# Two transformer layers with latent attention, gated linear attention and routed experts

A Trainium2 kernel in raw Bass, and a series of changes to it. Each change is traced through the code, then its result is given.

The kernel drives five engine queues in one block and orders them by hand with counting semaphores. Projection products go through four PSUM banks `jb`, two per pair: the tensor queue issues a pair, and the scalar engine evacuates it and counts `s_evac`. In the gated linear attention each of eight heads runs two state passes and fourteen decay levels; gpsimd forms differences in `dlt`, the scalar engine exponentiates them into the halves of `E`, the vector engine multiplies into `X`, and the tensor engine forms the products in `LB`. Products of the next head are spread over 19 slots by `HEAD_SLOTS`, issued by `fill` and evacuated by `drain`. `merge(n)` normalises and gates a head's output into `ymla`, and a routed expert loop follows.

## The inputs

The reference program's inputs, by name, type and shape:

~~~text
x: float32 [1, 512, 1024]
mem: float32 [1, 256, 1024]
positions: int32 [1, 512]
g_pre_mix: float32 [1, 1024]
g_mem: float32 [1, 1024]
w_in: float32 [1, 1024, 2560]
w_mem_kv: float32 [1, 1024, 512]
conv_w: float32 [1, 3, 256]
g_attn_out: float32 [1, 512]
g_conv_out: float32 [1, 256]
g_xattn_out: float32 [1, 256]
w_out: float32 [1, 1024, 1024]
g_post_mix: float32 [1, 1024]
g_pre_mlp: float32 [1, 1024]
w_up: float32 [1, 1024, 4096]
w_down: float32 [1, 4096, 1024]
g_post_mlp: float32 [1, 1024]
c_2: float32 [1, 1024]
ctx_2: float32 [1, 256, 1024]
c_ctx_2: float32 [1024]
w_mod_2: float32 [1, 1024, 6144]
b_mod_2: float32 [1, 6144]
norm_mix_g_2: float32 [1, 1024]
w_in_2: float32 [1, 1024, 8256]
mla_q_norm_g_2: float32 [1, 768]
w_q_b_2: float32 [1, 768, 1536]
mla_kv_norm_g_2: float32 [1, 256]
w_kv_b_2: float32 [1, 256, 2048]
hg_lb_logits_2: float32 [2, 2, 1024]
hg_norm_g_2: float32 [1, 128]
w_out_2: float32 [1, 1024, 1024]
norm_ffn_g_2: float32 [1, 1024]
w_router_2: float32 [1, 1024, 32]
b_router_2: float32 [1, 32]
w_gate_up_2: float32 [1, 32, 1024, 2048]
b_gate_up_2: float32 [1, 32, 2048]
w_down_2: float32 [1, 32, 1024, 1024]
b_down_2: float32 [1, 32, 1024]
final_norm_g_2: float32 [1024]
~~~

## The kernel

This version passes the check below. Parts that the changes do not touch are left out, as marked.

~~~python
import numpy as np
import concourse.bass as bass
from concourse import mybir
from contextlib import ExitStack
P = 128
D = 1024
DC = D // P
T = 512
TT = T // P
M = 256
TA = T + M
AC = TA // P
DFF = 4096
HEADS1, DH1 = 8, 64
EPS = 1e-6
NEG = -1e30
SLOT = 2048
RING = 5
N_EXP, TOPK = 32, 4
N_BLOCKS = T * TOPK // P + N_EXP
N_ROWS = (N_BLOCKS + 1) * P
MT = 24
MC = 1024
LEVELS = 7
C_Q, C_KV, C_KR, C_HQ, C_ZF, C_ZB, C_V, C_G, C_P7, C_P8 = 0, 768, 1024, 1088, 2112, 3136, 4160, 5184, 6208, 7232
VECS = [("g_pre_mix", 8), ("g_mem", 8), ("conv_w", 6), ("g_attn_out", 4), ("g_conv_out", 2), ("g_xattn_out", 2),
# ... lines 27 to 29 left out
VEC_AT = {}
# ... lines 31 to 34 left out
N_VEC = _n
CONSTS = [("ident", P), ("ones", P), ("rot", P), ("band", T), ("levels", 15 * P // 4), ("reset", TA),
          ("inv_freq", 1), ("rot_sign", 1), ("axial_cos", T), ("axial_sin", T), ("tri", P), ("expert_no", N_EXP),
          ("block_no", N_BLOCKS), ("token_no", TT)]
CONST_AT = {}
# ... lines 40 to 43 left out
N_CONST = _n
def weight_tiles():
    out = []
    def cols(name, at, n, kc=DC, k0=0):
        out.append((name, k0, kc, [(at, n)], n))
# ... lines 49 to 75 left out
WT = weight_tiles()
NT = len(WT)
def build(nc, wt, xT, memT, ctxT, pos, vecs, consts, wr, br, wgu, bgu, wdn, bdn, out, hrows, tokof, yrows, blk_dram, dbg=None, stop=None):
    fp32, i32, u8 = mybir.dt.float32, mybir.dt.int32, mybir.dt.uint8
    ALU, ACT, AX = mybir.AluOpType, mybir.ActivationFunctionType, mybir.AxisListType
    F = ACT
    ctx = ExitStack()
    with ctx:
        def sb(name, cols, dt=fp32):
            return ctx.enter_context(nc.sbuf_tensor(name, [P, cols], dt))
        def sem(name):
            return ctx.enter_context(nc.semaphore(name))
        def v3(ap, n):
            return ap.rearrange("p (a b) -> p a b", a=n)
# ... lines 90 to 101 left out
        G = ctx.enter_context(nc.psum_tensor("product_banks", [P, 2048], fp32))
        jb = [G[:, 512 * i:512 * i + 512] for i in range(4)]
        S = ctx.enter_context(nc.psum_tensor("score_banks", [P, 1024], fp32))
        PT = ctx.enter_context(nc.psum_tensor("turn_bank", [P, 512], fp32))
        PO = ctx.enter_context(nc.psum_tensor("out_bank", [P, 512], fp32))
        LB = [S[:, 0:512], S[:, 512:1024]]
        def const(name):
            k = dict(CONSTS)[name]
            return cst[:, CONST_AT[name]:CONST_AT[name] + k]
        def vcol(name, i=0, n=1):
            return vec[:, VEC_AT[name] + i:VEC_AT[name] + i + n]
# ... lines 113 to 115 left out
            def __init__(self, at=0):
                self.at = at
            def take(self, cols, n=None):
                a = arena[:, self.at:self.at + cols]
                self.at += cols
                assert self.at <= 32000, self.at
                return v3(a, n) if n else a
        A = Area()
# ... lines 124 to 141 left out
        A = Area(mark_h)
        mix_out = A.take(DC * T, DC)
        ffn = A.take(DFF // P * T, DFF // P)
        A = Area()
# ... lines 146 to 149 left out
        A = Area(mark2)
# ... lines 151 to 159 left out
        A = Area(mark2)
# ... lines 161 to 171 left out
        E = A.take(2 * TA, 2)
        X = A.take(2 * T, 2)
# ... lines 174 to 179 left out
        A = Area(mark2)
        mout2 = A.take(DC * T, DC)
        mw = arena[:, 0:MT * MC].rearrange("p (a b) -> p a b", a=MT)
        A = Area(MT * MC)
# ... lines 184 to 313 left out
        def tile_ap(t):
            _, _, kc, _, n = WT[t]
            s = t % RING
            return v3(ring[:, s * SLOT:s * SLOT + kc * n], kc)
# ... lines 318 to 320 left out
        def next_tile():
            state["tile"] += 1
            return state["tile"] - 1
        def pair(stage, groups, evacs):
            pairs.append((groups, evacs))
            stages.setdefault(stage, [len(pairs) - 1, len(pairs)])[1] = len(pairs)
# ... lines 327 to 340 left out
        def token_pair(stage, t, src, tiles, wcols, n, dst):
            groups, evacs = [], []
            for i, j in enumerate(tiles):
                w = tile_ap(t)
                mm = [(t, src[:, k, P * j:P * j + P], wcols(w, k)) for k in range(WT[t][2])]
                groups.append([(mm, P, 0, n)])
                evacs.append((dst[i], F.Copy, 1.0, 0.0, P, n))
            pair(stage, groups, evacs)
        plain = lambda w, k: w[:, k, :]
        for i in range(10):
# ... lines 351 to 354 left out
            elif i < 6:
                for j in (0, 2):
                    token_pair("in1", t, h, [j, j + 1], plain, 256,
                               [v1[:, j, 256 * (i - 4):256 * (i - 3)], v1[:, j + 1, 256 * (i - 4):256 * (i - 3)]])
            else:
                to = (cb, cc, cu, qx)[i - 6]
                feature_pair("side1", [t], h, T, [to[:, 0, :], to[:, 1, :]])
# ... lines 362 to 401 left out
        def head_part(t, part, src, width):
            w = tile_ap(t)
            return [([(t, w[:, k, P * part:P * part + P], src[:, k, 0:width]) for k in range(DC)], P, 0, width)]
        def head_values(t, tiles):
            w = tile_ap(t)
            return [([(t, ha[:, k, P * j:P * j + P], w[:, k, 0:P]) for k in range(DC)], P, P * i, P) for i, j in enumerate(tiles)]
# ... lines 408 to 410 left out
            def to(dst, func=F.Copy, cols=T):
                return (dst, func, 1.0, 0.0, P, cols)
# ... lines 413 to 428 left out
        def products_in(n):
            return sum(len(mm) for parts in pairs[n][0] for mm, _, _, _ in parts)
        def filled(stage, weights, i):
            a, b = stages[stage]
            total = sum(products_in(n) for n in range(a, b))
            done = total * sum(weights[:i + 1]) // sum(weights)
            n, left = a, done
            while n < b and products_in(n) <= left:
                left -= products_in(n)
                n += 1
            return done, n
        UNIT8, UNIT16, UNIT32 = [1] * 8, [1] * 16, [1] * 32
        HEAD_SLOTS = [7, 1, 5, 1] + [1] * 14 + [2]
        NORMS = [("pre_mix", x, 8, T), ("mem", mem, 8, M), ("attn", yatt, 4, T), ("conv", yconv, 2, T),
                 ("xattn", yxa, 2, T), ("post_mix", mix_out, 8, T), ("pre_mlp", x, 8, T), ("post_mlp", mix_out, 8, T),
                 ("mix2", x, 8, T), ("ctx", cx, 8, M), ("qin", qin, 6, T), ("ckv_lat", ckv, 2, T),
                 ("ckv_ctx", ckv[:, :, T:TA], 2, M)]
        NORMS += [(f"head{n}", osb.unsqueeze(1), 1, T) for n in range(8)]
        NORMS += [("ffn2", x, 8, T), ("final", x, 8, T)]
        NI = {n[0]: i for i, n in enumerate(NORMS)}
        chunk0 = [sum(n[2] for n in NORMS[:i]) for i in range(len(NORMS))]
        UNITS = []
        for hd in range(HEADS1):
            r = slice(64 * (hd % 2), 64 * (hd % 2) + 64)
            for i in range(TT):
# ... lines 454 to 458 left out
        U_X = len(UNITS)
# ... lines 460 to 465 left out
        U_M = len(UNITS)
# ... lines 467 to 479 left out
        ROPES = [(q1[:, c, :], cosT, sinT, P) for c in range(4)] + [(k1[:, c, :], cosT, sinT, P) for c in range(4)]
        ac_, as_ = const("axial_cos"), const("axial_sin")
        ROPES += [(kr[0:64, 0:T], ac_[0:64, :], as_[0:64, :], 64)]
        for g in range(4):
            ROPES += [(qr[0:64, 2 * (g % 2) + m, :], ac_[0:64, :], as_[0:64, :], 64) for m in range(2)]
        level_half = [P >> (i + 1) for i in range(LEVELS)]
        SEQ = [[4, 5, 0, 1, 2, 3], [5, 4, 3, 2, 1, 0]]
        tab_i = tab.bitcast(i32)
        desti_u = desti.bitcast(mybir.dt.uint32)
        NORM_FINAL = 13
        block = ctx.enter_context(nc.Block())
        @block.sync
        def _(sp):
            sp.dma_start(cst[:, :], consts).then_inc(s_const, 16)
            sp.dma_start(vec[:, :], vecs).then_inc(s_const, 16)
            sp.dma_start(x, xT).then_inc(s_in, 16)
            for t in range(NT if stop != "x1" else 72):
                if t >= RING:
                    sp.wait_ge(s_pair, last_pair_of[t - RING] + 1)
# ... lines 499 to 501 left out
            if dbg is None:
# ... lines 503 to 508 left out
                sp.wait_ge(s_tab, 1)
                nb = sp.value_load(tab_i[0:1, N_BLOCKS:N_BLOCKS + 1], min_val=T * TOPK // P, max_val=N_BLOCKS)
                def load_expert(e, b):
                    if b is not None:
# ... lines 513 to 515 left out
                    for t in range(MT):
                        if b is not None:
                            sp.wait_ge(s_used, b * MT + (t + 1 - MT))
                        if t < 16:
                            k, hf = t % 8, t // 8
                            src = wgu[bass.ds(e, 1), P * k:P * k + P, MC * hf:MC * hf + MC]
                        else:
                            k = t - 16
                            src = wdn[bass.ds(e, 1), P * k:P * k + P, :]
                        sp.dma_start(mw[:, t, :], src.rearrange("a p n -> (a p) n")).then_inc(s_w[t], 16)
                load_expert(sp.value_load(tab_i[0:1, 0:1], min_val=0, max_val=N_EXP - 1), None)
                with sp.Fori(1, nb) as b:
                    load_expert(sp.value_load(tab_i[0:1, bass.ds(b, 1)], min_val=0, max_val=N_EXP - 1), b)
                sp.wait_ge(s_norm, NORM_FINAL)
                sp.dma_start(out, fin).then_inc(s_end, 16)
                sp.wait_ge(s_end, 16)
            if dbg is not None:
                sp.wait_ge(s_hg if stop == "hg" else s_res, 1 if stop == "x1" else 8 if stop == "hg" else 2)
                src = x if stop != "hg" else ymla
                sp.dma_start(dbg, src).then_inc(s_end, 16)
                sp.wait_ge(s_end, 16)
        @block.gpsimd
        def _(gp):
            gp.dma_start(ang.bitcast(i32), pos.partition_broadcast(P)).then_inc(s_pos, 16)
            gp.dma_start(mem, memT).then_inc(s_tok, 16)
            gp.memset(zeros, 0.0).then_inc(s_zero, 1)
            gp.wait_ge(s_zero, 1)
            gp.dma_start(tokof.rearrange("(p n) o -> p (n o)", p=P),
                         zeros.bitcast(i32)[:, 0:N_ROWS // P]).then_inc(s_yclear, 16)
            gp.wait_ge(s_res, 1)
            gp.dma_start(cx, ctxT).then_inc(s_tok, 16)
            for n in range(8):
                gp.wait_ge(s_ec, 2 * n + 2)
                for L in range(14):
                    hf, d = level_half[L % LEVELS], L // LEVELS
                    nb = T // (2 * hf)
                    if L >= 2:
                        gp.wait_ge(s_e, 14 * n + L - 1)
                    c3 = cum[:, d, 0:T].rearrange("p (b s) -> p b s", s=2 * hf)
                    ref = c3[:, :, hf - 1:hf] if d == 0 else c3[:, :, hf:hf + 1]
                    gp.tensor_tensor(dlt[:, L % 2, 0:T].rearrange("p (b s) -> p b s", s=2 * hf), c3,
                                     ref.broadcast_to([P, nb, 2 * hf]), ALU.subtract).then_inc(s_d, 1)
            if dbg is not None:
                return
            gp.wait_ge(s_hg, 8)
            gp.wait_ge(s_yclear, 16)
            gp.wait_ge(s_dest, 1)
            for i in range(TT):
                for k in range(TOPK):
                    j = TOPK * i + k
                    gp.indirect_dma_start(tokof, bass.IndirectOffsetOnAxis(desti_u[:, j:j + 1], 0),
                                          tokno.bitcast(i32)[:, i:i + 1], None).then_inc(s_scat, 16)
            gp.wait_ge(s_scat, 16 * TT * TOPK)
            gp.wait_ge(s_hst, 16 * TT)
            gp.wait_ge(s_tab, 1)
            nb = gp.value_load(tab_i[0:1, N_BLOCKS:N_BLOCKS + 1], min_val=T * TOPK // P, max_val=N_BLOCKS)
            gp.memset(held[0:1, :], 0.0).then_inc(s_held, 1)
            def hold_waits(n):
                gp.wait_ge(s_held, n)
                gp.tensor_tensor(held[0:1, :], zeros[0:1, 0:1], zeros[0:1, 0:1], ALU.add).then_inc(s_held, 1)
            def gather(row, count, holds=None):
                gp.dma_start(idx_in.bitcast(i32), tokof[bass.ds(row, P), :]).then_inc(s_tk, 16)
                gp.wait_ge(s_tk, count)
                if holds is not None:
                    hold_waits(holds)
                gp.indirect_dma_start(xg, None, hrows, bass.IndirectOffsetOnAxis(idx_in.bitcast(mybir.dt.uint32), 0)).then_inc(s_ga, 16)
            gather(0, 16)
            with gp.Fori(0, nb) as b:
                gp.wait_ge(s_brow, b * 32 + 32)
                gp.wait_ge(s_y, b + 1)
# ... lines 586 to 589 left out
                gather(b * P + P, b * 16 + 32, b * 2 + 2)
            gp.wait_ge(s_yst, nb * 16 + 32)
            for i in range(TT):
                for k in range(TOPK):
                    j = TOPK * i + k
                    if j == 0:
                        gp.wait_ge(s_used, nb * MT)
                        hold_waits(nb * 2 + 1)
                    if j >= 2:
                        gp.wait_ge(s_acc, j - 1)
# ... lines 600 to 602 left out
        def _(pe):
# ... lines 604 to 622 left out
            def products(stage):
                for _ in product_steps(stage):
                    pass
            class Filler:
                def __init__(self, stage, weights):
                    self.steps, self.stage, self.weights, self.done = product_steps(stage), stage, weights, 0
                def fill(self, i):
                    upto, _ = filled(self.stage, self.weights, i)
                    while self.done < upto:
                        next(self.steps)
                        self.done += 1
                    if i == len(self.weights) - 1:
                        next(self.steps, None)
            def norm(name):
                n = NI[name]
                _, _, nch, w = NORMS[n]
                for c in range(nch):
                    g = chunk0[n] + c
                    pe.wait_ge(s_sq, g + 1)
                    nc.tensor.matmul(PT[:, 0:w], ones, sq[:, g % 2, 0:w], start=(c == 0), stop=(c == nch - 1)).then_inc(s_mm, 1)
            def rope(r):
                buf, _, _, rows = ROPES[r]
                if r >= 2:
                    pe.wait_ge(s_rope, r - 1)
                pe.wait_ge(s_rot_in, 1)
                nc.tensor.matmul(LB[r % 2][0:rows, :], rot[0:rows, 0:rows], buf, start=True, stop=True).then_inc(s_rot, 1)
            def scores(u):
                U = UNITS[u]
                if u:
                    pe.wait_ge(s_exp, u)
                for grp in U["sc"]:
                    for i, (l, r, a, b) in enumerate(grp):
                        ins = nc.tensor.matmul(S[:, a:b], l, r, start=(i == 0), stop=(i == len(grp) - 1))
                ins.then_inc(s_sc, 1)
            def values(u):
                U = UNITS[u]
# ... lines 659 to 675 left out
            def attention(a, b, filler=None):
                scores(a)
                for u in range(a, b):
                    if u + 1 < b:
                        scores(u + 1)
                    if filler:
                        filler.fill(u - a)
                    values(u)
            pe.wait_ge(s_const, 32)
            norm("pre_mix")
            norm("mem")
            pe.wait_ge(s_norm, 1)
            products("in1")
# ... lines 689 to 701 left out
            pe.wait_ge(s_modr, 1)
            norm("attn")
            norm("conv")
            norm("xattn")
            pe.wait_ge(s_norm, 5)
            products("out1")
            norm("post_mix")
            norm("pre_mlp")
            pe.wait_ge(s_norm, 6)
            products("up")
            pe.wait_ge(s_ffn, 16)
            products("down")
            norm("post_mlp")
            if stop == "x1":
                return
            norm("mix2")
            norm("ctx")
            pe.wait_ge(s_norm, 8)
            products("in2")
            norm("qin")
            norm("ckv_lat")
            norm("ckv_ctx")
            pe.wait_ge(s_evac, stages["in2"][1])
            rope(8)
            pe.wait_ge(s_norm, 11)
            products("mla0")
            for g in range(4):
# ... lines 729 to 731 left out
                pe.wait_ge(s_rope, 11 + 2 * g)
                attention(U_M + 8 * g, U_M + 8 * g + 8, Filler(f"mla{g + 1}", UNIT8) if g < 3 else None)
            products("hg0")
            for n in range(8):
                m = n % 2
                filler = Filler(f"hg{n + 1}", HEAD_SLOTS) if n < 7 else None
                def fill(i):
                    if filler:
                        filler.fill(i)
                pe.wait_ge(s_evac, stages[f"hg{n}"][1])
                for d in range(2):
                    fill(2 * d)
                    pe.wait_ge(s_kd, 2 * n + d + 1)
                    for c in range(AC):
                        ins = nc.tensor.transpose(S[:, P * c:P * c + P], E[:, d, P * c:P * c + P], ident)
                    ins.then_inc(s_kt, 1)
                    fill(2 * d + 1)
                    pe.wait_ge(s_ktc, 2 * n + d + 1)
                    for j in range(5):
                        c = SEQ[d][j]
                        dst = PT[:, P * j:P * j + P] if j < 4 else LB[1][:, 256:384]
                        ins = nc.tensor.matmul(dst, kT[:, c, :], hv[:, c, P * m:P * m + P], start=True, stop=True)
                    ins.then_inc(s_ds, 1)
                    pe.wait_ge(s_st, 2 * n + d + 1)
                for L in range(15):
                    l = 15 * n + L
                    pe.wait_ge(s_x, l + 1)
                    if l >= 2:
                        pe.wait_ge(s_at, l - 1)
                    for c in range(TT):
                        cs_ = slice(P * c, P * c + P)
                        to = LB[L % 2][:, cs_]
                        if L < 14:
                            ins = nc.tensor.matmul(to, X[:, L % 2, cs_], X[:, L % 2, cs_], start=True, stop=True)
                        else:
                            nc.tensor.matmul(to, kk[:, 0, cs_], qq[:, cs_], start=True, stop=False)
                            ins = nc.tensor.matmul(to, kk[:, 1, cs_], qq[:, cs_], start=False, stop=True)
                    ins.then_inc(s_p, 1)
                    if L < 14:
                        fill(4 + L)
                pe.wait_ge(s_at, 15 * n + 15)
                for c in range(TT):
                    cs_ = slice(P * c, P * c + P)
                    nc.tensor.matmul(PO[:, cs_], St[:, 1 + c, :], qe[:, 0, cs_], start=True, stop=False)
                    nc.tensor.matmul(PO[:, cs_], St[:, 5 + 1 + (3 - c), :], qe[:, 1, cs_], start=False, stop=False)
                    ins = nc.tensor.matmul(PO[:, cs_], hv[:, c, P * m:P * m + P], At[:, cs_], start=False, stop=True)
                ins.then_inc(s_o, 1)
                fill(18)
                norm(f"head{n}")
            pe.wait_ge(s_hg, 8)
            products("out2")
            if dbg is not None:
                return
            norm("ffn2")
            pe.wait_ge(s_norm, 12)
            pe.wait_ge(s_route_w, 32)
            for i in range(TT):
                ts = slice(P * i, P * i + P)
                for c in range(DC):
                    nc.tensor.matmul(PO[:, N_EXP * i:N_EXP * i + N_EXP], h3[:, c, ts], wrs[:, c, :], start=(c == 0), stop=False)
                ins = nc.tensor.matmul(PO[:, N_EXP * i:N_EXP * i + N_EXP], ones[0:1, :], brs[0:1, :], start=False, stop=True)
# ... lines 793 to 808 left out
            pe.wait_ge(s_tab, 1)
            nb = pe.value_load(tab_i[0:1, N_BLOCKS:N_BLOCKS + 1], min_val=T * TOPK // P, max_val=N_BLOCKS)
            def turn(src, dst, signal):
                for c in range(4):
                    ins = nc.tensor.transpose(dst[:, P * c:P * c + P], src[:, P * c:P * c + P], ident)
                ins.then_inc(signal, 1)
# ... lines 815 to 817 left out
            turn(xg[:, 512:1024], PT, s_xtp)
            with pe.Fori(0, nb) as b:
                pe.wait_ge(s_xtc, b * 2 + 2)
                for hf in range(2):
# ... lines 822 to 831 left out
                for k in range(DC):
# ... lines 833 to 847 left out
                    ins.then_inc(s_used, 1)
            pe.wait_ge(s_y, nb + 1)
            for i in range(TT):
                pe.wait_ge(s_acc, TOPK * i + TOPK)
# ... lines 852 to 855 left out
                ins.then_inc(s_tT, 1)
            norm("final")
        @block.scalar
        def _(act):
            steps = [0]
            def link(ins):
                steps[0] += 1
                ins.then_inc(s_act, 1)
                act.wait_ge(s_act, steps[0])
            copied = [0]
            def evacuate(stage):
                evacuate_to(stages[stage][1])
            def evacuate_to(b):
                a, copied[0] = copied[0], b
                for n in range(a, b):
                    act.wait_ge(s_pair, n + 1)
                    for m, (dst, func, scale, bias, rows, cols) in enumerate(pairs[n][1]):
                        src = jb[2 * (n % 2) + m][0:rows, 0:cols]
                        if len(dst.shape) == 3:
                            src = v3(src, dst.shape[1])
                        ins = nc.scalar.activation(dst, src, func, bias=bias, scale=scale)
                    ins.then_inc(s_evac, 1)
            def norm_root(name):
                n = NI[name]
                w = NORMS[n][3]
                act.wait_ge(s_ms, n + 1)
                nc.scalar.activation(ms[:, 0:w], ms[:, 0:w], F.Sqrt).then_inc(s_rt, 1)
            def exps(u):
                U = UNITS[u]
                act.wait_ge(s_max, u + 1)
                src = masked[:, 0:U["nk"]] if U["mask"] is not None else S[:, 0:U["nk"]]
                scale = 1.0 if U["mask"] is not None else U["scale"]
                nc.scalar.activation(U["pr"][:, u % 2, 0:U["nk"]], src, F.Exp, bias=small[:, u % 2:u % 2 + 1], scale=scale,
                                     accum_out=small[:, 2 + u % 2:3 + u % 2]).then_inc(s_exp, 1)
            def attention(a, b, stage=None, weights=None):
                exps(a)
                for u in range(a, b):
                    U = UNITS[u]
# ... lines 894 to 905 left out
            for half in range(2):
                act.dma_start(yrows[:, 512 * half:512 * half + 512].rearrange("(p b) n -> p b n", p=P),
                              zeros.unsqueeze(1).broadcast_to([P, N_ROWS // P, 512])).then_inc(s_yst, 16)
            norm_root("pre_mix")
            norm_root("mem")
            act.wait_ge(s_ang, 1)
            nc.scalar.activation(sinT, trn, F.Sin).then_inc(s_sin, 1)
# ... lines 913 to 919 left out
            for n in ("attn", "conv", "xattn"):
                norm_root(n)
            evacuate("out1")
            norm_root("post_mix")
            norm_root("pre_mlp")
            evacuate("up")
            evacuate("down")
            norm_root("post_mlp")
            if stop == "x1":
                return
            norm_root("mix2")
            norm_root("ctx")
            evacuate("in2")
            for n in ("qin", "ckv_lat", "ckv_ctx"):
                norm_root(n)
            evacuate("mla0")
            for g in range(4):
                attention(U_M + 8 * g, U_M + 8 * g + 8, f"mla{g + 1}" if g < 3 else None, UNIT8)
            act.wait_ge(s_lb, 1)
            nc.scalar.activation(small[:, 96:128], small[:, 96:128], F.Exp).then_inc(s_lbe, 1)
            evacuate("hg0")
            for n in range(8):
                m = n % 2
                def drain(i):
                    if n < 7:
                        if i == 0 and n:
                            act.wait_ge(s_hg, n)
                        evacuate_to(filled(f"hg{n + 1}", HEAD_SLOTS, i)[1])
                link(nc.scalar.activation(E[:, 0, 0:T], hq[:, m, :], F.Sigmoid))
                nc.scalar.activation(E[:, 1, 0:T], hg[:, m, :], F.Sigmoid).then_inc(s_sil, 1)
                for d in range(2):
                    act.wait_ge(s_f, 2 * n + d + 1)
                    link(nc.scalar.activation(lnA, lnA, F.Ln))
                    z = zs[:, 2 * d + m, :]
                    nc.scalar.activation(z, z, F.Ln).then_inc(s_ln, 1)
                    act.wait_ge(s_cum, 2 * n + d + 1)
                    link(nc.scalar.activation(E[:, d, :], dlt[:, d, :], F.Exp, scale=-1.0))
                    link(nc.scalar.activation(X[:, d, :], cum[:, d, 0:T], F.Exp))
                    ends = v3(cum[:, d, :], AC)[:, :, P - 1 if d == 0 else 0]
                    nc.scalar.activation(el[:, d, :], ends, F.Exp).then_inc(s_ec, 1)
                    drain(2 * d)
                    act.wait_ge(s_kt, 2 * n + d + 1)
                    nc.scalar.activation(kT.rearrange("p a b -> p (a b)"), S[:, 0:TA], F.Copy).then_inc(s_ktc, 1)
                    drain(2 * d + 1)
                for L in range(14):
                    l = 14 * n + L
                    act.wait_ge(s_d, l + 1)
                    if L >= 2:
                        act.wait_ge(s_x, 15 * n + L - 1)
                    hf = level_half[L % LEVELS]
                    fwd = L < LEVELS
                    dv = dlt[:, L % 2, 0:T].rearrange("p (b s) -> p b s", s=2 * hf)
                    ev = E[:, L % 2, 0:T].rearrange("p (b s) -> p b s", s=2 * hf)
                    up, lo = slice(hf, 2 * hf), slice(0, hf)
                    qh, kh = (up, lo) if fwd else (lo, up)
                    link(nc.scalar.activation(ev[:, :, qh], dv[:, :, qh], F.Exp))
                    nc.scalar.activation(ev[:, :, kh], dv[:, :, kh], F.Exp, scale=-1.0).then_inc(s_e, 1)
                    if L:
                        drain(3 + L)
                drain(17)
                act.wait_ge(s_o, n + 1)
                nc.scalar.activation(osb, PO[:, :], F.Copy).then_inc(s_osb, 1)
                drain(18)
                norm_root(f"head{n}")
            evacuate("out2")
            if dbg is not None:
                return
            norm_root("ffn2")
            act.wait_ge(s_top, 1)
            for i in range(TT):
                ins = nc.scalar.activation(prob[:, 4 * i:4 * i + 4], top8[:, i, 0:4], F.Exp, bias=small[:, 144 + i:145 + i],
                                           accum_out=small[:, 148 + i:149 + i])
            ins.then_inc(s_tope, 1)
            for i in range(TT):
                act.wait_ge(s_hT, i + 1)
                nc.scalar.activation(hr[:, i, :], S[:, :], F.Copy).then_inc(s_hc, 1)
            act.wait_ge(s_tab, 1)
            nb = act.value_load(tab_i[0:1, N_BLOCKS:N_BLOCKS + 1], min_val=T * TOPK // P, max_val=N_BLOCKS)
            def copy_turned(n, src, at, signal_in, signal, dst):
                act.wait_ge(signal_in, n)
                d = dst.rearrange("p a b -> p (a b)")[:, 512 * at:512 * at + 512]
                nc.scalar.activation(d, src[:, :], F.Copy).then_inc(signal, 1)
            copy_turned(1, PT, 0, s_xtp, s_xtc, xTb)
            copy_turned(2, PT, 1, s_xtp, s_xtc, xTb)
            with act.Fori(0, nb) as b:
                act.wait_ge(s_glu, b * 2 + 1)
                nc.scalar.activation(sig, glu, F.Sigmoid, scale=1.702).then_inc(s_sig, 1)
# ... lines 1007 to 1014 left out
            for i in range(TT):
                act.wait_ge(s_tT, i + 1)
                nc.scalar.activation(yT[:, :, P * i:P * i + P], v3(S[:, :], DC), F.Copy).then_inc(s_tTc, 1)
            norm_root("final")
        @block.vector
        def _(dve):
            steps = [0]
            V = nc.vector
            def link(ins):
                steps[0] += 1
                ins.then_inc(s_vec, 1)
                dve.wait_ge(s_vec, steps[0])
            def norm_stats(name, dim=None):
                n = NI[name]
                _, src, nch, w = NORMS[n]
                for c in range(nch):
                    g = chunk0[n] + c
                    if g >= 2:
                        dve.wait_ge(s_mm, g - 1)
                    V.tensor_tensor(sq[:, g % 2, 0:w], src[:, c, 0:w], src[:, c, 0:w], ALU.mult).then_inc(s_sq, 1)
                dve.wait_ge(s_mm, chunk0[n] + nch)
                V.tensor_scalar(ms[:, 0:w], PT[:, 0:w], 1.0 / (P * nch), EPS, ALU.mult, ALU.add).then_inc(s_ms, 1)
                dve.wait_ge(s_rt, n + 1)
                link(V.reciprocal(rstd[:, 0:w], ms[:, 0:w]))
            def norm_apply(name, dst, gain):
                _, src, nch, w = NORMS[NI[name]]
                for c in range(nch):
                    ins = V.scalar_tensor_tensor(dst[:, c, 0:w], src[:, c, 0:w], gain(c), rstd[:, 0:w], ALU.mult, ALU.mult)
                ins.then_inc(s_norm, 1)
            def norm(name, dst, vname):
                norm_stats(name)
                norm_apply(name, dst, lambda c: vcol(vname, c))
            def rope(r):
                buf, co, si, rows = ROPES[r]
                dve.wait_ge(s_rot, r + 1)
                if r:
                    dve.wait_ge(s_rope, r)
                t = tmp2 if r >= 8 else ang
                link(V.tensor_tensor(t[0:rows, :], LB[r % 2][0:rows, :], si, ALU.mult))
                link(V.tensor_tensor(buf, buf, co, ALU.mult))
                V.tensor_tensor(buf, buf, t[0:rows, :], ALU.add).then_inc(s_rope, 1)
            def maxes(u):
                U = UNITS[u]
# ... lines 1058 to 1067 left out
            def attention(a, b):
                maxes(a)
                for u in range(a, b):
                    U = UNITS[u]
                    dve.wait_ge(s_exp, u + 1)
                    link(V.reciprocal(small[:, 4:5], small[:, 2 + u % 2:3 + u % 2]))
                    pr = U["pr"][:, u % 2, 0:U["nk"]]
                    V.tensor_scalar(pr, pr, small[:, 4:5], None, ALU.mult).then_inc(s_prob, 1)
                    if u + 1 < b:
                        maxes(u + 1)
# ... lines 1078 to 1092 left out
            PI = 3.1415925
# ... lines 1094 to 1125 left out
            def add_normed(name, gain):
                norm_stats(name)
                _, src, nch, w = NORMS[NI[name]]
                for c in range(nch):
                    link(V.scalar_tensor_tensor(src[:, c, :], src[:, c, :], gain(c), rstd[:, :], ALU.mult, ALU.mult))
                    link(V.tensor_tensor(x[:, c, :], x[:, c, :], src[:, c, :], ALU.add))
            add_normed("post_mix", lambda c: vcol("g_post_mix", c))
            norm("pre_mlp", h, "g_pre_mlp")
            for i in range(16):
                dve.wait_ge(s_evac, stages["up"][0] + i + 1)
# ... lines 1136 to 1145 left out
            def modulated(name, dst, j, shift, who):
                norm_stats(name)
                _, src, nch, w = NORMS[NI[name]]
                for c in range(nch):
                    link(V.scalar_tensor_tensor(dst[:, c, 0:w], src[:, c, 0:w], gm[:, j, c:c + 1], rstd[:, 0:w], ALU.mult, ALU.mult))
                    ins = V.tensor_scalar(dst[:, c, 0:w], dst[:, c, 0:w], modv[:, 8 * shift + c, who:who + 1], None, ALU.add)
                    if c < nch - 1:
                        link(ins)
                ins.then_inc(s_norm, 1)
# ... lines 1155 to 1157 left out
            dve.wait_ge(s_evac, stages["in2"][1])
            norm("qin", qin, "mla_q_norm_g_2")
            norm("ckv_lat", ckv, "mla_kv_norm_g_2")
            norm("ckv_ctx", ckv[:, :, T:TA], "mla_kv_norm_g_2")
            rope(8)
            for g in range(4):
# ... lines 1164 to 1171 left out
            link(V.tensor_tensor(lb, lbv[:, :, 0, :], lbv[:, :, 1, :], ALU.max))
            link(V.tensor_tensor(lbe[:, :, 0, :], lbv[:, :, 0, :], lb, ALU.subtract))
            V.tensor_tensor(lbe[:, :, 1, :], lbv[:, :, 1, :], lb, ALU.subtract).then_inc(s_lb, 1)
            dve.wait_ge(s_lbe, 1)
            link(V.tensor_tensor(olb, lbe[:, :, 0, :], lbe[:, :, 1, :], ALU.add))
            link(V.reciprocal(olb, olb))
            link(V.tensor_tensor(lb, lbe[:, :, 0, :], olb, ALU.mult))
            link(V.tensor_scalar(olb, lb, -1.0, 1.0, ALU.mult, ALU.add))
            def merge(n):
                m = n % 2
                dve.wait_ge(s_osb, n + 1)
                norm_stats(f"head{n}")
                link(V.scalar_tensor_tensor(osb, osb, vcol("hg_norm_g_2"), rstd[:, :], ALU.mult, ALU.mult))
                link(V.tensor_tensor(osb, osb, hg[:, m, :], ALU.mult))
                link(V.tensor_tensor(osb, osb, s8[:, m, :], ALU.mult))
                link(V.tensor_tensor(ymla[:, n, :], ymla[:, n, :], s7[:, m, :], ALU.mult))
                V.tensor_tensor(ymla[:, n, :], ymla[:, n, :], osb, ALU.add).then_inc(s_hg, 1)
            for n in range(8):
# ... lines 1190 to 1194 left out
                    for d in range(2):
# ... lines 1196 to 1201 left out
                        link(V.tensor_tensor(z, z, lnA, ALU.add))
                        cd = cum[:, d, :]
                        if d == 0:
                            link(V.tensor_tensor_scan(cd, const("reset"), z, 0.0, ALU.mult, ALU.add))
                        else:
                            link(V.tensor_tensor_scan(cd[:, ::-1], const("reset"), z[:, ::-1], 0.0, ALU.mult, ALU.add))
                        c3 = v3(cd, AC)
                        far = c3[:, :, P - 1:P] if d == 0 else c3[:, :, 0:1]
                        V.tensor_tensor(v3(dlt[:, d, :], AC), c3, far.broadcast_to([P, AC, P]), ALU.subtract).then_inc(s_cum, 1)
                        dve.wait_ge(s_ec, 2 * n + d + 1)
                        link(V.tensor_tensor(qe[:, d, :], qq, X[:, d, :], ALU.mult))
                        V.tensor_tensor(E[:, d, :], E[:, d, :], kk[:, d, :], ALU.mult).then_inc(s_kd, 1)
                        dve.wait_ge(s_ds, 2 * n + d + 1)
                        link(V.tensor_copy(St[:, 5 * d, :], PT[:, 0:P]))
                        for j in range(1, 5):
                            src = PT[:, P * j:P * j + P] if j < 4 else LB[1][:, 256:384]
                            c = SEQ[d][j]
                            ins = V.scalar_tensor_tensor(St[:, 5 * d + j, :], St[:, 5 * d + j - 1, :], el[:, d, c:c + 1], src,
                                                         ALU.mult, ALU.add)
                            if j < 4:
                                link(ins)
                        ins.then_inc(s_st, 1)
                    def views(a, hf):
                        return a.rearrange("p (b s) -> p b s", s=2 * hf)
                    def gather(L):
                        dve.wait_ge(s_p, 15 * n + L + 1)
                        if 15 * n + L:
                            dve.wait_ge(s_at, 15 * n + L)
                        mk = level_masks[:, L:L + 1, :].broadcast_to([P, TT, P])
                        V.copy_predicated(v3(At, TT), mk, v3(LB[L % 2], TT)).then_inc(s_at, 1)
                    for L in range(14):
                        dve.wait_ge(s_e, 14 * n + L + 1)
                        hf, d = level_half[L % LEVELS], L // LEVELS
                        up, lo = slice(hf, 2 * hf), slice(0, hf)
                        qh, kh = (up, lo) if d == 0 else (lo, up)
                        ev, xv = views(E[:, L % 2, 0:T], hf), views(X[:, L % 2, :], hf)
                        link(V.tensor_tensor(xv[:, :, qh], ev[:, :, qh], views(qq, hf)[:, :, qh], ALU.mult))
                        V.tensor_tensor(xv[:, :, kh], ev[:, :, kh], views(kk[:, d, 0:T], hf)[:, :, kh], ALU.mult).then_inc(s_x, 1)
                        if L >= 1:
                            gather(L - 1)
                    V.memset(small[:, 8:9], 0.0).then_inc(s_x, 1)
                    gather(13)
                    gather(14)
                    merge(n)
            dve.wait_ge(s_evac, stages["out2"][1])
            for c in range(DC):
                ins = V.scalar_tensor_tensor(x[:, c, :], mout2[:, c, :], modv[:, 16 + c, 0:1], x[:, c, :], ALU.mult, ALU.add)
                if c < DC - 1:
                    link(ins)
            ins.then_inc(s_res, 1)
            if dbg is not None:
                return
            dve.wait_ge(s_res, 2)
            modulated("ffn2", h3, 2, 3, 0)
            dve.wait_ge(s_lgp, 1)
            link(V.tensor_copy(lg, v3(PO[:, 0:TT * N_EXP], TT)))
# ... lines 1258 to 1262 left out
            hot3 = hot.rearrange("p (a e) -> p a e", e=N_EXP)
            en = const("expert_no").unsqueeze(1).broadcast_to([P, 16, N_EXP])
            i3 = idxf.rearrange("p a b -> p (a b)").unsqueeze(2).broadcast_to([P, 16, N_EXP])
            link(V.tensor_tensor(hot3, en, i3, ALU.is_equal))
            V.tensor_reduce(member, hot.rearrange("p (i k e) -> p i e k", i=TT, k=TOPK), AX.X, ALU.add).then_inc(s_mem, 1)
# ... lines 1268 to 1274 left out
            link(V.tensor_tensor_scan(block_end, ones[:, 0:N_EXP], blocks_of, 0.0, ALU.mult, ALU.add))
            link(V.tensor_tensor(first_row, block_end, blocks_of, ALU.subtract))
            link(V.tensor_scalar(first_row, first_row, float(P), None, ALU.mult))
            link(V.tensor_tensor(rank, v3(PO[:, 128:128 + TT * N_EXP], TT), first_row.unsqueeze(1).broadcast_to([P, TT, N_EXP]), ALU.add))
            for i in range(TT):
                a = hot2.rearrange("p (i k e) -> p i k e", i=TT, k=TOPK)[:, i]
                h_ = hot.rearrange("p (i k e) -> p i k e", i=TT, k=TOPK)[:, i]
                link(V.tensor_tensor(a, h_, rank[:, i:i + 1, :].broadcast_to([P, TOPK, N_EXP]), ALU.mult))
            link(V.tensor_reduce(destf, hot2.rearrange("p (a e) -> p a e", e=N_EXP), AX.X, ALU.add))
            link(V.tensor_copy(tokno.bitcast(i32), const("token_no")))
            V.tensor_copy(desti.bitcast(i32), destf).then_inc(s_dest, 1)
            cm = cmpb[0:1, :].rearrange("p (b e) -> p b e", e=N_EXP)
            link(V.tensor_tensor(cm, block_end[0:1, :].unsqueeze(1).broadcast_to([1, N_BLOCKS, N_EXP]),
                                 const("block_no")[0:1, :].unsqueeze(2).broadcast_to([1, N_BLOCKS, N_EXP]), ALU.is_le))
            link(V.tensor_reduce(block_expert[0:1, :], cm, AX.X, ALU.add))
            link(V.tensor_scalar(tab_i[0:1, 0:N_BLOCKS], block_expert[0:1, :], float(N_EXP - 1), None, ALU.min))
            V.tensor_copy(tab_i[0:1, N_BLOCKS:N_BLOCKS + 1], block_end[0:1, N_EXP - 1:N_EXP]).then_inc(s_tab, 1)
            dve.wait_ge(s_tab, 1)
            nb = dve.value_load(tab_i[0:1, N_BLOCKS:N_BLOCKS + 1], min_val=T * TOPK // P, max_val=N_BLOCKS)
            LOOP_STEPS = 5
            V.memset(small[:, 9:10], 0.0).then_inc(s_y, 1)
            with dve.Fori(0, nb) as b:
                done = [0]
                def step(ins):
                    done[0] += 1
                    ins.then_inc(s_vl, 1)
                    dve.wait_ge(s_vl, b * LOOP_STEPS + done[0])
# ... lines 1302 to 1334 left out
def constants():
    c = np.zeros((P, N_CONST), np.float32)
    def put(name, a):
        c[:, CONST_AT[name]:CONST_AT[name] + dict(CONSTS)[name]] = a
# ... lines 1339 to 1361 left out
    put("inv_freq", np.tile(inv.astype(np.float32), 4)[:, None])
    row, col = np.repeat(np.arange(T // 64), 64).astype(np.float32), np.tile(np.arange(64), T // 64).astype(np.float32)
    ax = np.float32(10000.0) ** (-np.arange(16, dtype=np.float32) / np.float32(16))
    a = np.concatenate([row[:, None] * ax, col[:, None] * ax], axis=1).T
    put("axial_cos", np.tile(np.cos(a), (4, 1)))
    put("axial_sin", np.tile(np.sin(a), (4, 1)))
# ... lines 1368 to 1373 left out
    def fm(a):
        a = np.asarray(a)
        return np.ascontiguousarray(a.T.reshape(-1, P, a.shape[0]).transpose(1, 0, 2))
# ... lines 1377 to 1396 left out
ORDER = ["wt", "xT", "memT", "ctxT", "pos", "vecs", "consts", "wr", "br", "wgu", "bgu", "wdn", "bdn"]
DEBUG = None
def kernel(**inputs):
# ... lines 1400 to 1403 left out
    args = [nc.dram_tensor(f"in_{k}", arrays[f"in_{k}"].shape, mybir.dt.from_np(arrays[f"in_{k}"].dtype),
                           kind="ExternalInput").ap() for k in ORDER]
    f32, i32 = mybir.dt.float32, mybir.dt.int32
    out = nc.dram_tensor("outT", (P, DC, T), f32, kind="ExternalOutput").ap()
    hrows = nc.dram_tensor("h_rows", (T, D), f32).ap()
    tokof = nc.dram_tensor("token_of_row", (N_ROWS, 1), i32).ap()
    yrows = nc.dram_tensor("y_rows", (N_ROWS, D), f32).ap()
    blk = nc.dram_tensor("block_table", (1, 64), i32).ap()
# ... lines 1412 to 1419 left out
~~~

## The check

Each version is built for the chip and then run in the instruction-level simulator with its race detector on. The run must end, and the outputs must be finite and agree with the reference within bounds. A version can fail by a data race (a PSUM bank conflict among them), a semaphore race, a deadlock, NaN or inf, wrong values, a read of memory that it has not written, or a refusal by the build. The simulator fills memory that was never written with NaN and refuses most reads of bytes that still belong to an earlier tile.

## Change 1, to the kernel above

~~~diff
--- before.py
+++ after.py
@@ -438,7 +438,7 @@
                 n += 1
             return done, n
         UNIT8, UNIT16, UNIT32 = [1] * 8, [1] * 16, [1] * 32
-        HEAD_SLOTS = [7, 1, 5, 1] + [1] * 14 + [2]
+        HEAD_SLOTS = [18, 4, 13, 2] + [2] * 14 + [5]
         NORMS = [("pre_mix", x, 8, T), ("mem", mem, 8, M), ("attn", yatt, 4, T), ("conv", yconv, 2, T),
                  ("xattn", yxa, 2, T), ("post_mix", mix_out, 8, T), ("pre_mlp", x, 8, T), ("post_mlp", mix_out, 8, T),
                  ("mix2", x, 8, T), ("ctx", cx, 8, M), ("qin", qin, 6, T), ("ckv_lat", ckv, 2, T),
@@ -741,6 +741,8 @@
                 pe.wait_ge(s_evac, stages[f"hg{n}"][1])
                 for d in range(2):
                     fill(2 * d)
+                    if d == 0 and n:
+                        norm(f"head{n - 1}")
                     pe.wait_ge(s_kd, 2 * n + d + 1)
                     for c in range(AC):
                         ins = nc.tensor.transpose(S[:, P * c:P * c + P], E[:, d, P * c:P * c + P], ident)
@@ -777,7 +779,7 @@
                     ins = nc.tensor.matmul(PO[:, cs_], hv[:, c, P * m:P * m + P], At[:, cs_], start=False, stop=True)
                 ins.then_inc(s_o, 1)
                 fill(18)
-                norm(f"head{n}")
+            norm("head7")
             pe.wait_ge(s_hg, 8)
             products("out2")
             if dbg is not None:
@@ -957,6 +959,8 @@
                     link(nc.scalar.activation(X[:, d, :], cum[:, d, 0:T], F.Exp))
                     ends = v3(cum[:, d, :], AC)[:, :, P - 1 if d == 0 else 0]
                     nc.scalar.activation(el[:, d, :], ends, F.Exp).then_inc(s_ec, 1)
+                    if d == 0 and n:
+                        norm_root(f"head{n - 1}")
                     drain(2 * d)
                     act.wait_ge(s_kt, 2 * n + d + 1)
                     nc.scalar.activation(kT.rearrange("p a b -> p (a b)"), S[:, 0:TA], F.Copy).then_inc(s_ktc, 1)
@@ -964,8 +968,6 @@
                 for L in range(14):
                     l = 14 * n + L
                     act.wait_ge(s_d, l + 1)
-                    if L >= 2:
-                        act.wait_ge(s_x, 15 * n + L - 1)
                     hf = level_half[L % LEVELS]
                     fwd = L < LEVELS
                     dv = dlt[:, L % 2, 0:T].rearrange("p (b s) -> p b s", s=2 * hf)
@@ -980,7 +982,7 @@
                 act.wait_ge(s_o, n + 1)
                 nc.scalar.activation(osb, PO[:, :], F.Copy).then_inc(s_osb, 1)
                 drain(18)
-                norm_root(f"head{n}")
+            norm_root("head7")
             evacuate("out2")
             if dbg is not None:
                 return
~~~

The change re-weights HEAD_SLOTS, moves each head's norm on the tensor queue and norm_root on the scalar queue into the next head, and drops a scalar wait on s_x, leaving merge(n) in place. Two things are to be checked: whether merge(n) can get s_mm and s_rt before the next head's s_f is needed, and whether each half of E is read before the scalar engine rewrites it.

At the end of head 0 `merge(0)` runs `norm_stats("head0")`, which waits for `s_mm` at 75 and then `s_rt` at 14. The tensor queue can supply the first in its head 1. The root stands in the scalar queue's head 1, behind its waits for `s_f` and `s_cum` at 3. The third `s_cum` increment is vector work of head 1, behind `merge(0)`. That circle is a deadlock at the end of head 0.

In head 0, level 2 of the scalar engine writes `E[:, 0]`, which the vector engine's level 0 reads. The scalar engine waits for `s_d` at 3, and gpsimd's third subtraction waited for `s_e` at 1, the scalar engine's own level 0. `drain(4)` between them waits only for a pair that ends in slot 4. A head consumes 112 products in runs of DC = 8: 32 for `hq`, `hg`, `s7`, `s8`, 32 for the `zs` gates, 48 for `hv`. Slot 4 goes from 112·37//70 = 59 to 62, with no multiple of 8.

So level 2 can overwrite the half before level 0 reads it. This data race precedes `merge(0)` on the vector queue, so it is met first.

Verdict: it fails with a data race.

Result: the version failed with a data race.

~~~text
RaceCondition: Single-core race (core 0)
READ(arena) without proper synchronization with prior op WRITE(arena) which is Activation instruction #482, but this READ is only synchronized with Activation instructions through #479.
Prior Instruction I-7274 : ACT Activation wait:S[level_difference]>=3 out=[dt.float32@arena_set+24848:[[32000, 128], [32, 16], [1, 16]]] in=[dt.float32@arena_set+23312:[[32000, 128], [32, 16], [1, 16]], 0, 1, 0] func=ActivationFunctionType.Exp  update:S[scalar_step]++1
Current Instruction I-9507 : DVE TensorTensor wait:S[level_exps]>=1 out=[dt.float32@arena_set+26432:[[32000, 128], [128, 4], [1, 64]]] in=[dt.float32@arena_set+24896:[[32000, 128], [128, 4], [1, 64]], dt.float32@arena_set+22848:[[32000, 128], [128, 4], [1, 64]]] op=AluOpType.mult  update:S[vector_step]++1
~~~

## Change 2, to the kernel above

~~~diff
--- before.py
+++ after.py
@@ -544,17 +544,6 @@
                          zeros.bitcast(i32)[:, 0:N_ROWS // P]).then_inc(s_yclear, 16)
             gp.wait_ge(s_res, 1)
             gp.dma_start(cx, ctxT).then_inc(s_tok, 16)
-            for n in range(8):
-                gp.wait_ge(s_ec, 2 * n + 2)
-                for L in range(14):
-                    hf, d = level_half[L % LEVELS], L // LEVELS
-                    nb = T // (2 * hf)
-                    if L >= 2:
-                        gp.wait_ge(s_e, 14 * n + L - 1)
-                    c3 = cum[:, d, 0:T].rearrange("p (b s) -> p b s", s=2 * hf)
-                    ref = c3[:, :, hf - 1:hf] if d == 0 else c3[:, :, hf:hf + 1]
-                    gp.tensor_tensor(dlt[:, L % 2, 0:T].rearrange("p (b s) -> p b s", s=2 * hf), c3,
-                                     ref.broadcast_to([P, nb, 2 * hf]), ALU.subtract).then_inc(s_d, 1)
             if dbg is not None:
                 return
             gp.wait_ge(s_hg, 8)
@@ -741,6 +730,8 @@
                 pe.wait_ge(s_evac, stages[f"hg{n}"][1])
                 for d in range(2):
                     fill(2 * d)
+                    if d == 0 and n:
+                        norm(f"head{n - 1}")
                     pe.wait_ge(s_kd, 2 * n + d + 1)
                     for c in range(AC):
                         ins = nc.tensor.transpose(S[:, P * c:P * c + P], E[:, d, P * c:P * c + P], ident)
@@ -777,7 +768,7 @@
                     ins = nc.tensor.matmul(PO[:, cs_], hv[:, c, P * m:P * m + P], At[:, cs_], start=False, stop=True)
                 ins.then_inc(s_o, 1)
                 fill(18)
-                norm(f"head{n}")
+            norm("head7")
             pe.wait_ge(s_hg, 8)
             products("out2")
             if dbg is not None:
@@ -957,6 +948,8 @@
                     link(nc.scalar.activation(X[:, d, :], cum[:, d, 0:T], F.Exp))
                     ends = v3(cum[:, d, :], AC)[:, :, P - 1 if d == 0 else 0]
                     nc.scalar.activation(el[:, d, :], ends, F.Exp).then_inc(s_ec, 1)
+                    if d == 0 and n:
+                        norm_root(f"head{n - 1}")
                     drain(2 * d)
                     act.wait_ge(s_kt, 2 * n + d + 1)
                     nc.scalar.activation(kT.rearrange("p a b -> p (a b)"), S[:, 0:TA], F.Copy).then_inc(s_ktc, 1)
@@ -964,8 +957,6 @@
                 for L in range(14):
                     l = 14 * n + L
                     act.wait_ge(s_d, l + 1)
-                    if L >= 2:
-                        act.wait_ge(s_x, 15 * n + L - 1)
                     hf = level_half[L % LEVELS]
                     fwd = L < LEVELS
                     dv = dlt[:, L % 2, 0:T].rearrange("p (b s) -> p b s", s=2 * hf)
@@ -980,7 +971,7 @@
                 act.wait_ge(s_o, n + 1)
                 nc.scalar.activation(osb, PO[:, :], F.Copy).then_inc(s_osb, 1)
                 drain(18)
-                norm_root(f"head{n}")
+            norm_root("head7")
             evacuate("out2")
             if dbg is not None:
                 return
@@ -1211,6 +1202,8 @@
                         dve.wait_ge(s_ec, 2 * n + d + 1)
                         link(V.tensor_tensor(qe[:, d, :], qq, X[:, d, :], ALU.mult))
                         V.tensor_tensor(E[:, d, :], E[:, d, :], kk[:, d, :], ALU.mult).then_inc(s_kd, 1)
+                        if d == 0 and n:
+                            merge(n - 1)
                         dve.wait_ge(s_ds, 2 * n + d + 1)
                         link(V.tensor_copy(St[:, 5 * d, :], PT[:, 0:P]))
                         for j in range(1, 5):
@@ -1223,13 +1216,25 @@
                         ins.then_inc(s_st, 1)
                     def views(a, hf):
                         return a.rearrange("p (b s) -> p b s", s=2 * hf)
+                    def difference(L):
+                        hf, d = level_half[L % LEVELS], L // LEVELS
+                        c3 = views(cum[:, d, 0:T], hf)
+                        ref = c3[:, :, hf - 1:hf] if d == 0 else c3[:, :, hf:hf + 1]
+                        nb = T // (2 * hf)
+                        V.tensor_tensor(views(dlt[:, L % 2, 0:T], hf), c3, ref.broadcast_to([P, nb, 2 * hf]),
+                                        ALU.subtract).then_inc(s_d, 1)
                     def gather(L):
                         dve.wait_ge(s_p, 15 * n + L + 1)
                         if 15 * n + L:
                             dve.wait_ge(s_at, 15 * n + L)
                         mk = level_masks[:, L:L + 1, :].broadcast_to([P, TT, P])
                         V.copy_predicated(v3(At, TT), mk, v3(LB[L % 2], TT)).then_inc(s_at, 1)
+                    difference(0)
                     for L in range(14):
+                        if L < 13:
+                            if L >= 1:
+                                pass
+                            difference(L + 1)
                         dve.wait_ge(s_e, 14 * n + L + 1)
                         hf, d = level_half[L % LEVELS], L // LEVELS
                         up, lo = slice(hf, 2 * hf), slice(0, hf)
@@ -1242,7 +1247,7 @@
                     V.memset(small[:, 8:9], 0.0).then_inc(s_x, 1)
                     gather(13)
                     gather(14)
-                    merge(n)
+            merge(7)
             dve.wait_ge(s_evac, stages["out2"][1])
             for c in range(DC):
                 ins = V.scalar_tensor_tensor(x[:, c, :], mout2[:, c, :], modv[:, 16 + c, 0:1], x[:, c, :], ALU.mult, ALU.add)
~~~

The change moves the level differences from gpsimd to the vector engine, delays each head's norm, norm_root and merge into the next head, and drops a scalar wait on s_x. Two things are to be checked: whether fill(0) can finish ahead of norm without an evacuation that waits on s_hg, and whether s_d now implies that the vector engine has read the half of E being rewritten.

A head consumes 112 products in runs of DC = 8: 32 for `hq`, `hg`, `s7` and `s8`, 32 for the two TA-wide gates in `zs`, 48 for six `hv` tiles. With weights summing to 30, `fill(0)` issues 112·7//30 = 26. `pe.wait_ge(s_evac, stages[f"hg{n}"][1])` has freed all four banks, and two pairs of two groups hold at least 32. So `fill(0)` needs no `drain(0)`, and `norm` follows it to give `merge(n - 1)` its `s_mm`.

The scalar engine rewrites `E[:, L % 2]` after `s_d` reaches 14n + L + 1, the count of `difference(L)`. From level 2 on, that call stands in vector iteration L − 1, behind both multiplies of level L − 2, the last readers of that half. The Trainium skill's PSUM page states that the VectorE queue is strict FIFO, so `s_d` comes after those reads.

From level 2 on, `difference(L)` itself overwrites `dlt[:, L % 2]` behind iteration L − 2's wait for `s_e` at 14n + L − 1, by which the scalar engine has read that half.

Verdict: it passes the check.

Result: the version passed the check.

## Change 3, to the kernel above

~~~diff
--- before.py
+++ after.py
@@ -438,7 +438,7 @@
                 n += 1
             return done, n
         UNIT8, UNIT16, UNIT32 = [1] * 8, [1] * 16, [1] * 32
-        HEAD_SLOTS = [7, 1, 5, 1] + [1] * 14 + [2]
+        HEAD_SLOTS = [9, 2, 7, 1] + [2] * 14 + [2]
         NORMS = [("pre_mix", x, 8, T), ("mem", mem, 8, M), ("attn", yatt, 4, T), ("conv", yconv, 2, T),
                  ("xattn", yxa, 2, T), ("post_mix", mix_out, 8, T), ("pre_mlp", x, 8, T), ("post_mlp", mix_out, 8, T),
                  ("mix2", x, 8, T), ("ctx", cx, 8, M), ("qin", qin, 6, T), ("ckv_lat", ckv, 2, T),
@@ -741,6 +741,8 @@
                 pe.wait_ge(s_evac, stages[f"hg{n}"][1])
                 for d in range(2):
                     fill(2 * d)
+                    if d == 0 and n:
+                        norm(f"head{n - 1}")
                     pe.wait_ge(s_kd, 2 * n + d + 1)
                     for c in range(AC):
                         ins = nc.tensor.transpose(S[:, P * c:P * c + P], E[:, d, P * c:P * c + P], ident)
@@ -777,7 +779,7 @@
                     ins = nc.tensor.matmul(PO[:, cs_], hv[:, c, P * m:P * m + P], At[:, cs_], start=False, stop=True)
                 ins.then_inc(s_o, 1)
                 fill(18)
-                norm(f"head{n}")
+            norm("head7")
             pe.wait_ge(s_hg, 8)
             products("out2")
             if dbg is not None:
@@ -957,6 +959,8 @@
                     link(nc.scalar.activation(X[:, d, :], cum[:, d, 0:T], F.Exp))
                     ends = v3(cum[:, d, :], AC)[:, :, P - 1 if d == 0 else 0]
                     nc.scalar.activation(el[:, d, :], ends, F.Exp).then_inc(s_ec, 1)
+                    if d == 0 and n:
+                        norm_root(f"head{n - 1}")
                     drain(2 * d)
                     act.wait_ge(s_kt, 2 * n + d + 1)
                     nc.scalar.activation(kT.rearrange("p a b -> p (a b)"), S[:, 0:TA], F.Copy).then_inc(s_ktc, 1)
@@ -980,7 +984,7 @@
                 act.wait_ge(s_o, n + 1)
                 nc.scalar.activation(osb, PO[:, :], F.Copy).then_inc(s_osb, 1)
                 drain(18)
-                norm_root(f"head{n}")
+            norm_root("head7")
             evacuate("out2")
             if dbg is not None:
                 return
@@ -1211,6 +1215,8 @@
                         dve.wait_ge(s_ec, 2 * n + d + 1)
                         link(V.tensor_tensor(qe[:, d, :], qq, X[:, d, :], ALU.mult))
                         V.tensor_tensor(E[:, d, :], E[:, d, :], kk[:, d, :], ALU.mult).then_inc(s_kd, 1)
+                        if d == 0 and n:
+                            merge(n - 1)
                         dve.wait_ge(s_ds, 2 * n + d + 1)
                         link(V.tensor_copy(St[:, 5 * d, :], PT[:, 0:P]))
                         for j in range(1, 5):
@@ -1242,7 +1248,7 @@
                     V.memset(small[:, 8:9], 0.0).then_inc(s_x, 1)
                     gather(13)
                     gather(14)
-                    merge(n)
+            merge(7)
             dve.wait_ge(s_evac, stages["out2"][1])
             for c in range(DC):
                 ins = V.scalar_tensor_tensor(x[:, c, :], mout2[:, c, :], modv[:, 16 + c, 0:1], x[:, c, :], ALU.mult, ALU.add)
~~~

The change re-weights HEAD_SLOTS and delays each head's norm, norm_root and merge into the next head, keeping the scalar wait on s_x and the gpsimd differences. Two things are to be checked: whether the vector engine has read the delayed norm's sum from PT before the state products overwrite it, and whether fill(0) can finish ahead of norm without an evacuation that waits on s_hg.

In head n the tensor queue's `norm(f"head{n - 1}")` writes `PT`, and `merge(n - 1)` reads it in the `V.tensor_scalar` that counts `s_ms`. The state products write `PT` again behind `pe.wait_ge(s_ktc, 2 * n + d + 1)`. That count comes from the scalar copy into `kT`, which stands behind `norm_root(f"head{n - 1}")` and its `act.wait_ge(s_ms, n + 1)`. So the read has completed before `s_ktc` can let the overwrite go. The norm's own write follows the tensor queue's wait on `s_st` in head n − 1, after the last reads of the old states.

A head consumes 112 products in runs of DC = 8: 32 for `hq`, `hg`, `s7`, `s8`, 32 for the `zs` gates, 48 for `hv`. `fill(0)` issues 112·9//49 = 20, and the four banks freed by the wait on `s_evac` take two pairs of at least 16. It needs no `drain(0)`. `norm` then waits for `s_sq`, which `merge(n - 1)` gives after `s_osb`; `s_mm`, `s_rt` and `s_hg` follow in turn, and `drain(0)` proceeds.

Verdict: it passes the check.

Result: the version passed the check.

## Change 4, on top of change 2

~~~diff
--- before.py
+++ after.py
@@ -438,7 +438,7 @@
                 n += 1
             return done, n
         UNIT8, UNIT16, UNIT32 = [1] * 8, [1] * 16, [1] * 32
-        HEAD_SLOTS = [7, 1, 5, 1] + [1] * 14 + [2]
+        HEAD_SLOTS = [18, 4, 13, 2] + [2] * 14 + [5]
         NORMS = [("pre_mix", x, 8, T), ("mem", mem, 8, M), ("attn", yatt, 4, T), ("conv", yconv, 2, T),
                  ("xattn", yxa, 2, T), ("post_mix", mix_out, 8, T), ("pre_mlp", x, 8, T), ("post_mlp", mix_out, 8, T),
                  ("mix2", x, 8, T), ("ctx", cx, 8, M), ("qin", qin, 6, T), ("ckv_lat", ckv, 2, T),
~~~

The change replaces the weights in HEAD_SLOTS, which set how many of the next head's products are issued and evacuated at each of the 19 slots. Two things are to be checked: whether the products of fill(0) fit the free jb banks without an evacuation that waits on s_hg, and whether later fills never need a bank whose drain waits on work that follows them on the tensor queue.

A head consumes 112 products in runs of DC = 8: 32 for `hq`, `hg`, `s7`, `s8`, 32 for the two `zs` gates, 48 for six `hv` tiles. The weights sum to 70, so `fill(0)` issues 112·18//70 = 28. The wait on `s_evac` that opens the head has emptied all four banks, and pair n uses `jb[2 * (n % 2) + m]`, so two pairs of at least 16 products fit. The third pair starts past product 32, and `norm` is reached without `drain(0)`.

`drain(0)` needs `s_hg`, whose `s_mm` comes from that `norm`, ahead of `fill(1)`. `drain(1)` and `drain(3)` follow scalar waits on `s_kt`, counted before `fill(1)` and `fill(3)`. `drain(2)` follows vector work that needs the first `s_ds`, counted before `fill(2)`.

In the levels, `drain(4 + L)` needs `difference(L + 1)`, which follows `gather(L - 2)` and its `s_p`; `fill(4 + L)` comes after level L's products. `drain(17)` needs no further tensor count, and `drain(18)` waits for `s_o`, counted before `fill(18)`. Every bank is freed by work ahead of the fill that needs it.

Verdict: it passes the check.

Result: the version passed the check.

## Change 5, on top of change 2

~~~diff
--- before.py
+++ after.py
@@ -438,7 +438,7 @@
                 n += 1
             return done, n
         UNIT8, UNIT16, UNIT32 = [1] * 8, [1] * 16, [1] * 32
-        HEAD_SLOTS = [7, 1, 5, 1] + [1] * 14 + [2]
+        HEAD_SLOTS = [4, 1, 3, 1] + [1] * 14 + [1]
         NORMS = [("pre_mix", x, 8, T), ("mem", mem, 8, M), ("attn", yatt, 4, T), ("conv", yconv, 2, T),
                  ("xattn", yxa, 2, T), ("post_mix", mix_out, 8, T), ("pre_mlp", x, 8, T), ("post_mlp", mix_out, 8, T),
                  ("mix2", x, 8, T), ("ctx", cx, 8, M), ("qin", qin, 6, T), ("ckv_lat", ckv, 2, T),
~~~

The change replaces the weights in HEAD_SLOTS, so that the next head's products are spread differently over the same 19 slots. Two things are to be checked: whether every pair is issued and evacuated by the last slot, with fill and drain agreeing on the boundaries, and whether the products of fill(0) fit the free jb banks without an evacuation that waits on s_hg.

The list has 4 + 14 + 1 = 19 weights with sum 24. The tensor queue calls `fill` for 0 to 3 in the two state passes, for 4 to 17 in the levels and for 18 after `s_o`. The scalar queue calls `drain` for 0 to 3, for 4 to 16 through `drain(3 + L)`, and for 17 and 18. Both use `filled` with the same weights, which returns a product count and the pairs wholly inside it, so a drain waits only for pairs that the matching fill has issued. At slot 18 the weight sum equals the whole, `done` equals `total`, and every pair is issued and evacuated.

A head consumes 112 products in runs of DC = 8: 32 for `hq`, `hg`, `s7`, `s8`, 32 for the `zs` gates, 48 for `hv`. `fill(0)` issues 112·4//24 = 18. `pe.wait_ge(s_evac, stages[f"hg{n}"][1])` has freed four banks, room for two pairs of at least 16 products each. So `fill(0)` ends without `drain(0)`, and `norm` behind it supplies the `s_mm` that leads to `s_hg`.

Verdict: it passes the check.

Result: the version passed the check.

## Change 6, on top of change 5

~~~diff
--- before.py
+++ after.py
@@ -730,8 +730,6 @@
                 pe.wait_ge(s_evac, stages[f"hg{n}"][1])
                 for d in range(2):
                     fill(2 * d)
-                    if d == 0 and n:
-                        norm(f"head{n - 1}")
                     pe.wait_ge(s_kd, 2 * n + d + 1)
                     for c in range(AC):
                         ins = nc.tensor.transpose(S[:, P * c:P * c + P], E[:, d, P * c:P * c + P], ident)
@@ -971,7 +969,7 @@
                 act.wait_ge(s_o, n + 1)
                 nc.scalar.activation(osb, PO[:, :], F.Copy).then_inc(s_osb, 1)
                 drain(18)
-            norm_root("head7")
+                norm_root(f"head{n}")
             evacuate("out2")
             if dbg is not None:
                 return
~~~

The change removes the delayed per-head norm from the tensor queue, keeping norm("head7"), and puts norm_root for each head back at the head's end beside the delayed one. Two things are to be checked: whether the tensor queue supplies the s_mm increment that each merge awaits, and whether the s_ms awaited by each norm_root can arrive before the scalar engine starts the next head.

The norms ahead of the heads hold 74 chunks, so `merge(0)` waits for `s_mm` at 75. The tensor queue's only remaining head norm is `norm("head7")`, after the loop, so nothing in head 1 raises `s_mm` past 74. That alone would stop `merge(0)`, but the vector engine does not get so far.

At the end of head 0 the scalar queue calls `norm_root("head0")`, which waits for `s_ms` at 14 while the earlier norms have left it at 13. The fourteenth increment is in `merge(0)`, which the vector queue holds in head 1 behind `dve.wait_ge(s_ec, 2 * n + d + 1)`, a wait for 3. `s_ec` stands at 2, and its third increment is the scalar engine's activation into `el` in head 1, behind the blocked `norm_root("head0")`.

The circle is closed: scalar waits for vector's `s_ms`, and vector cannot reach `merge(0)` without scalar's `s_ec`. The tensor queue enters head 1, finishes `fill(0)` and stays at its wait for `s_kd` at 3, which the vector engine counts only after that same `s_ec`. The kernel deadlocks.

Verdict: it deadlocks.

Result: the version deadlocked.

~~~text
DeadlockException: Deadlock detected!
simulate(): machine quiescent with 63 timeline(s) still parked — deadlock:
  core 0 I-11197: parked on DeviceAcquire { device: Engine { engine: Activation, component: WAIT_STAGE }, role: OTHER, parts: DeviceParts { mask: 65535, mode: 0 } }
  core 0 I-11198: parked on DeviceAcquire { device: Engine { engine: Activation, component: WAIT_STAGE }, role: OTHER, parts: DeviceParts { mask: 65535, mode: 0 } }
  core 0 I-11199: parked on DeviceAcquire { device: Engine { engine: Activation, component: WAIT_STAGE }, role: OTHER, parts: DeviceParts { mask: 65535, mode: 0 } }
  core 0 I-11200: parked on DeviceAcquire { device: Engine { engine: Activation, component: WAIT_STAGE }, role: OTHER, parts: DeviceParts { mask: 65535, mode: 0 } }
[cut]
~~~
